# A change to a kernel

A Trainium2 kernel in raw Bass. Each change is traced through the code before it is run; then its result is given, and at the end why.

## The inputs

From the reference program:

~~~python
D_MODEL = 1024
BATCH = 1
SEQ = 512
DEPTH = 2
GRID_W = 64
CTX_LEN = 256
EPS = 1e-6
N_MOD = 6
FNET_GROUPS = 4
FNET_GROUP_DIM = 128
FNET_WIDTH = FNET_GROUPS * FNET_GROUP_DIM
SSD_HEADS = 16
SSD_HEAD_DIM = 64
SSD_INNER = SSD_HEADS * SSD_HEAD_DIM
SSD_GROUPS = 4
SSD_STATE = 128
SSD_CONV = 5
SSD_CHUNK = 128
SSD_CONV_DIM = SSD_INNER + 2 * SSD_GROUPS * SSD_STATE
EVEN_IN = FNET_WIDTH + SSD_INNER + SSD_CONV_DIM + 2 * SSD_HEADS
EVEN_OUT = FNET_WIDTH + SSD_INNER
MLA_HEADS = 16
MLA_NOPE = 64
MLA_ROPE = 32
MLA_QK = MLA_NOPE + MLA_ROPE
MLA_V = 64
MLA_Q_LORA = 384
MLA_KV_LORA = 256
ODD_IN = MLA_Q_LORA + MLA_KV_LORA + MLA_ROPE
ROPE_THETA = 10000.0
Q_BLOCK = 128
PEER_HEADS = 8
PEER_KEYS = 128
PEER_EXPERTS = PEER_KEYS * PEER_KEYS
PEER_QDIM = 256
PEER_TOPK = 16
PEER_TOKEN_BLOCK = 128
kernel_name = "hybrid_fnet_ssd_mla_peer_dit_block"
~~~

The reference program's inputs, by name, type and shape:

~~~text
x: float32 [1, 512, 1024]
c: float32 [1, 1024]
ctx: float32 [1, 256, 1024]
c_ctx: float32 [1024]
l0_w_ada: float32 [1024, 6144]
l0_b_ada: float32 [6144]
l0_norm1: float32 [1024]
l0_w_in: float32 [1024, 3616]
l0_conv_w: float32 [5, 2048]
l0_conv_b: float32 [2048]
l0_dt_bias: float32 [2, 16]
l0_a_log: float32 [2, 16]
l0_d_skip: float32 [2, 16]
l0_ssd_norm: float32 [1024]
l0_w_out: float32 [1536, 1024]
l0_norm2: float32 [1024]
l0_peer_wq: float32 [1024, 2048]
l0_peer_keys: float32 [8, 2, 128, 128]
l0_peer_u: float32 [16384, 1024]
l0_peer_v: float32 [16384, 1024]
l1_w_ada: float32 [1024, 6144]
l1_b_ada: float32 [6144]
l1_norm1: float32 [1024]
l1_w_dqkv: float32 [1024, 672]
l1_q_a_norm: float32 [384]
l1_kv_a_norm: float32 [256]
l1_w_uq: float32 [384, 1536]
l1_w_ukv: float32 [256, 2048]
l1_q_norm: float32 [96]
l1_k_norm: float32 [96]
l1_w_o: float32 [1024, 1024]
l1_norm2: float32 [1024]
l1_peer_wq: float32 [1024, 2048]
l1_peer_keys: float32 [8, 2, 128, 128]
l1_peer_u: float32 [16384, 1024]
l1_peer_v: float32 [16384, 1024]
~~~

## The kernel

This version passes the check below. Parts that the changes do not touch are left out, as marked.

~~~python
from contextlib import ExitStack
import concourse.bass as bass
from concourse import mybir
F32 = mybir.dt.float32
BF16 = mybir.dt.bfloat16
U32 = mybir.dt.uint32
ALU = mybir.AluOpType
ACT = mybir.ActivationFunctionType
AX_X = mybir.AxisListType.X
P = 128
D = 1024
KD = D // P
LAT, CTX = 512, 256
TL, TC = LAT // P, CTX // P
# ... lines 15 to 21 left out
SG, SN = 4, 128
# ... lines 23 to 32 left out
PH, PK, PQ, TOPK = 8, 128, 256, 16
# ... lines 34 to 260 left out
def project_stage(core, d):
# ... lines 262 to 288 left out
    first = [signal(core, f"w_in_first{c}_loaded") for c in range(2)]
    use = {2: (0, 1), 3: (1, 1), 4: (0, 2), 6: (1, 2), 7: (0, 3)}
    plan = {c: (c, first[c], first[c]["base"]) for c in range(2)}
# ... lines 292 to 528 left out
def fourier_stage(core, d):
# ... lines 530 to 545 left out
    with nc.Block() as block:
# ... lines 547 to 551 left out
        def _(pe):
# ... lines 553 to 562 left out
            for n in range(2 * GROUPS):
                g = n // 2
                tiles, first, tb, L = ((TL // 2, 0, cl, LAT), (TC // 2, TL, cc, CTX))[n % 2]
# ... lines 566 to 568 left out
                for odd in range(2):
                    for t in range(tiles):
                        for part in range(2):
                            a = part * L + odd * H
                            i = pe.matmul(core["ps"][:, 4 + n % 4, odd * H:(odd + 1) * H],
                                          uv[:, first + odd * tiles + t, g * 256 + part * P:g * 256 + (part + 1) * P],
                                          tb[:, t, a:a + H],
                                          start=(t == 0 and part == 0), stop=(t == tiles - 1 and part == 1))
# ... lines 577 to 594 left out
def ssd_stage(core, d):
# ... lines 596 to 627 left out
    steps = [(r, t, g) for r in range(2) for t in order[r] for g in range(SG)]
    NS = len(steps)
    assert NS == 6 * KD
    opening = [t == order[r][0] for r, t, _g in steps]
    closing = [t == order[r][-1] for r, t, _g in steps]
# ... lines 633 to 635 left out
    gated_at = {n: steps[n][1] for n in range(SG * TT + SG - 1, NS - 1, SG)}
    groups = [(0, 1), (0, 2), (1, 0), (1, 1), (1, 2)]
    assert len(groups) * (KD + 1) <= NS
# ... lines 639 to 651 left out
    with nc.Block() as block:
# ... lines 653 to 682 left out
        def _(act):
            for n, (r, t, g) in enumerate(steps):
# ... lines 685 to 704 left out
        def _(dve):
            def mask(n):
                r = steps[n][0]
# ... lines 708 to 720 left out
            def add(n):
                r, t, g = steps[n]
# ... lines 723 to 770 left out
        def _(pool):
            for n, (r, t, g) in enumerate(steps):
# ... lines 773 to 782 left out
        def _(pe):
            pe.wait_ge(sl["sem"], sl["base"])
            def front(n):
                r, t, g = steps[n]
# ... lines 787 to 797 left out
            for n, (r, t, g) in enumerate(steps):
# ... lines 799 to 914 left out
def mla_up_stage(core, d):
# ... lines 916 to 954 left out
    with nc.Block() as block:
# ... lines 956 to 1010 left out
        def _(dve):
# ... lines 1012 to 1035 left out
            for n, (q, t, s) in enumerate(items):
                W = QK if q else NOPE
                S, R = ss[:, n % 3, :], rs[:, n % 3, :]
# ... lines 1039 to 1047 left out
                dve.reciprocal(R, R).then_inc(iv["sem"], up(iv))
# ... lines 1049 to 1051 left out
                if not q:
                    dve.tensor_tensor(row[:, :, 0:NOPE], o.rearrange("p (h c) -> p h c", c=P)[:, :, 0:NOPE],
                                      bcast(R, NOPE), ALU.mult).then_inc(rw["sem"], up(rw))
                    dve.tensor_tensor(row[:, :, NOPE:], kr[:, t:t + 1, :].to_broadcast([P, NH, ROPE]),
                                      bcast(R, ROPE), ALU.mult).then_inc(rd["sem"], up(rd))
                    continue
                dve.tensor_tensor(row, o[:, 0:NH * QK].rearrange("p (h c) -> p h c", c=QK), bcast(R, QK),
# ... lines 1059 to 1147 left out
                dve.reciprocal(rc[:, n:n + 1], sm[:, n:n + 1]).then_inc(iv["sem"], up(iv))
                dve.wait_ge(iv["sem"], at(iv, n + 1))
                dve.tensor_scalar(pr[n % 2], pr[n % 2], rc[:, n:n + 1], None, ALU.mult).then_inc(nr["sem"], up(nr))
            def out(m):
                dve.wait_ge(pv["sem"], at(pv, m + 1))
                dve.tensor_copy(ot[:, m // 2, (m % 2) * 2 * P:(m % 2 + 1) * 2 * P],
                                core["ps"][:, 6 + m % 2, 0:2 * P]).then_inc(oo["sem"], up(oo))
            for n in range(N + 5):
                if n < N:
                    peak(n)
                if 1 <= n <= N:
                    normalise(n - 1)
                if n >= 8 and n % 4 == 0:
                    out(n // 4 - 2)
        @block.scalar
        def _(act):
            for n in range(N + 2):
                if n >= 2:
                    u = n - 2
                    m, a, j = u // 4, u // 2 % 2, u % 2
                    act.wait_ge(tr["sem"], at(tr, u + 1))
                    if m >= 2:
                        act.wait_ge(pv["sem"], at(pv, m - 1))
                    act.activation(pt[m % 2][a][:, :, j * P:(j + 1) * P],
                                   pair(core, 4)[:, 0:TOK].rearrange("p (t l) -> p t l", l=P),
                                   ACT.Copy).then_inc(pc["sem"], up(pc))
                if n < N:
                    act.wait_ge(mx["sem"], at(mx, n + 1))
                    if n >= 2:
                        act.wait_ge(tr["sem"], at(tr, n - 1))
                    act.activation(pr[n % 2], pair(core, 2 * (n % 2))[:, 0:TOK], ACT.Exp,
                                   bias=nm[:, n:n + 1], scale=scale,
                                   accum_out=sm[:, n:n + 1]).then_inc(ex["sem"], up(ex))
    close(core)
ROWS = 2 * D
BATCH = 4
NB = TOPK // BATCH
SIDE = PQ // 2
RING = 32
CHA, CH = 17, 25
PEER_MAPS = (
    {"groups": ((0,), (1, 2), (3, 4, 5)), "halves": 3, "w": RO, "g1": L0 + 15360, "g2": L0 + 17408,
     "diag": L0 + 18432, "wq": L0 + 20480, "sc": L0 + 22528, "keys": L0 + 24064,
     "rep": (L0 + 3072, L0 + 5120), "ht": HO,
     "slots": [RO + n * ROWS for n in range(6)] + [L0] + [L0 + 7168 + n * ROWS for n in range(5)]},
    {"groups": ((0,), (1, 2, 3)), "halves": 4, "w": RO + SLOT, "g1": HO + 16384, "g2": HO + 17408,
     "diag": HO + 18432, "wq": XO + TL * D, "sc": HO + 19968, "keys": HO + 21504,
     "rep": (HO + 22528, HO + 24576), "ht": HO + 26624,
     "slots": [HO + n * ROWS for n in range(8)] + [RO + SLOT + n * ROWS for n in range(4)]},
)
PREP_XN, PREP_H, PREP_DN, PREP_JUNK = L0 + 2048, MISC - D, HO + KD * ODD_IN, C_TRI + 448
REP_AT = (1, 2)
QS = 64
NQ = P // QS
PREP_AT = (130, 139, 148, 157, 168)
PREP = 13
def peer_block(core, d, layer, lhs, K):
    nc = core["nc"]
    m = PEER_MAPS[layer]
    groups = m["groups"]
    tiles = sum(len(g) for g in groups)
    steps = tiles * PH
    POS = steps * NB
    events = [(h, g) for g in groups for h in range(PH)]
    E = len(events)
    order = [(h, t) for h, g in events for t in g]
    index = {ht_: c for c, ht_ in enumerate(order)}
# ... lines 1215 to 1237 stand in the diff
    NS = len(slots)
    x = view(core, XO, TT, D)
    rep = [view(core, o, NQ, D) for o in m["rep"]]
    xn = view(core, m["rep"][1], 2, D)
    ht = view(core, m["ht"], KD, tiles * P)
    wcols = [view(core, m["w"] + c * K * 512, K, 512) for c in range(2)]
    conds = 2 if tiles > TL else 1
    g1 = view(core, m["g1"], conds, D)
    g2 = view(core, m["g2"], D)
    diag = view(core, m["diag"], 2, BATCH, QS)
    gated = view(core, m["diag"] + 2 * BATCH * QS, 2, TOPK // 2, QS)
    ident2 = view(core, C_ID2, QS)
    wq = view(core, m["wq"], 2, KD, SIDE)
    sc = view(core, m["sc"], 2, 3, 2 * PK).rearrange("p a b (s k) -> p a b s k", s=2)
    keys = view(core, m["keys"], 2, 2, PK)
    expert = view(core, MISC, RING, TOPK).bitcast(U32)
    gate = view(core, MISC + RING * TOPK, RING, TOPK)
    qb = view(core, MISC + 1600, 384)
    top = [MISC + 2 * RING * TOPK]
    def take(*shape):
        n = 1
        for s in shape:
            n *= s
        v = view(core, top[0], *shape)
        top[0] += n
        return v
    best = take(2, TOPK)
    where = take(2, TOPK).bitcast(U32)
    wheref = take(2, TOPK)
    score = take(TOPK)
    pick = take(TOPK).bitcast(U32)
    halves = take(2, TOPK).bitcast(U32)
    halvesf = take(2, TOPK)
    ef = take(2 * TOPK)
    shifted = take(TOPK)
    raised = take(TOPK)
    total = take(2)
    dots = take(TOPK)
    gel = take(TOPK)
    xg = take(2, 2 * TOPK)
    assert top[0] <= MISC + 1600
    rest = view(core, C_TRI, 2, PK)
    cand2 = view(core, C_TRI + 2 * PK, TOPK, TOPK)
    cand = view(core, C_TRI + 4 * PK, TOPK, TOPK)
    hot = view(core, C_TRI, 2 * TOPK, TOPK)
    iota = view(core, C_IOTA, TOPK)
    flat = lambda v: v.rearrange("p a b -> p (a b)")
    ss = view(core, S_PEER, TT)
    rstd = view(core, S_PEER + 8, TT)
    ss1 = view(core, S_PEER + 16, TT)
    rstd1 = view(core, S_PEER + 24, TT)
    ssl = view(core, S_PEER + 32, TT, 2)
    rstdl = view(core, S_PEER + 44, TT, 2)
    mod = view(core, S_MOD + layer * 96, 6, 2 * KD)
    shift, scale = (mod[:, 3 + n, :].rearrange("p (k c) -> p k c", c=2) for n in range(2))
    mod1 = view(core, S_MOD + 96, 6, 2 * KD)
    shift1, scale1 = (mod1[:, n, :].rearrange("p (k c) -> p k c", c=2) for n in range(2))
    down = view(core, HO, KD, ODD_IN)
    xp = view(core, PREP_XN, D)
    hp = view(core, PREP_H, KD, P)
    dn = view(core, PREP_DN, ODD_IN)
    junk = view(core, PREP_JUNK, QL)
    an = view(core, S_AN, 5)
    kpe = view(core, S_KPE, TT, ROPE)
    qat = view(core, T_O, 3, LAT)
    kvt = view(core, T_O + 3 * LAT, 2, TOK)
    sig = lambda name: signal(core, name)
# ... lines 1305 to 1362 left out
    wq_d = d[f"wq{layer}"].rearrange("p (e k n) -> p e k n", e=2 * PH, k=KD)
    keys_d = d[f"keys{layer}"].rearrange("p (h n) -> p h n", h=PH)
# ... lines 1365 to 1367 left out
    with nc.Block() as block:
        @block.sync
        def _(sp):
            def load_side(e, side):
                sp.dma_start(wq[:, side], wq_d[:, 2 * events[e][0] + side]
                             ).then_inc(wql[side]["sem"], up(wql[side], 16))
# ... lines 1374 to 1389 left out
            for e in range(1, E):
                if layer == 1 and stored < tiles - 1 and query_at.get(e, 0) > NB * PH * (stored + 1) + 4:
# ... lines 1392 to 1400 left out
            if layer == 1:
                for t in range(stored, tiles):
                    store(t)
                sp.wait_ge(st["sem"], at(st, 16 * tiles))
            else:
                sp.wait_ge(qmm["sem"], at(qmm, 2 * E))
                sp.wait_ge(rpt["sem"], at(rpt, NQ * tiles))
# ... lines 1408 to 1411 left out
                sp.wait_ge(free["sem"], at(free, steps * TOPK))
# ... lines 1413 to 1416 left out
                sp.wait_ge(rdy["sem"], at(rdy, steps))
# ... lines 1418 to 1422 left out
        def _(pool):
            for i in range(steps):
                c = index[i % PH, i // PH]
                pool.wait_ge(rdy["sem"], at(rdy, c + 1))
                for k in range(TOPK):
                    u = i * TOPK + k
                    if u < NS:
                        pool.wait_ge(omm["sem"], at(omm, 2 * tiles if layer == 0 or u >= 8 else 0))
                        if layer == 0:
                            pool.wait_ge(oad["sem"], at(oad, 2 * tiles))
# ... lines 1433 to 1438 left out
        def _(pe):
# ... lines 1440 to 1472 left out
            def spread_rows(t, j):
                n = NQ * t + j
                pe.wait_ge(ncl["sem"], at(ncl, tiles if t else 1))
                pe.wait_ge(nch["sem"], at(nch, tiles if t else 1))
# ... lines 1477 to 1495 left out
            def query(e, side):
                h, g = events[e]
                pe.wait_ge(wql[side]["sem"], at(wql[side], 16 * (e + 1)))
                if e:
                    pe.wait_ge(sev["sem"], at(sev, 2 * e - 1 + side))
                pe.wait_ge(ncl["sem"], at(ncl, g[-1] + 1))
                pe.wait_ge(nch["sem"], at(nch, g[-1] + 1))
                for k in range(KD):
                    i = pe.matmul(core["ps"][:, 2 + side, 0:len(g) * P], wq[:, side, k, :],
                                  ht[:, k, g[0] * P:(g[-1] + 1) * P], start=(k == 0), stop=(k == KD - 1))
                i.then_inc(qmm["sem"], up(qmm))
            def scores(e, side):
                g = events[e][1]
                pe.wait_ge(kyl[e % 2]["sem"], at(kyl[e % 2], 16 * (e // 2 + 1)))
                pe.wait_ge(qev["sem"], at(qev, 2 * e + side + 1))
                o = side * P if len(g) == 1 else 0
                for j in range(len(g)):
                    i = pe.matmul(core["ps"][:, 2 + side, j * P:(j + 1) * P], qb[:, o + j * P:o + (j + 1) * P],
                                  keys[:, e % 2, side, :], start=True, stop=True)
                i.then_inc(smm["sem"], up(smm))
            def prepare(u, p):
                if p == 4:
                    pe.wait_ge(prw["sem"], at(prw, 3 * u + 3))
                    if u:
                        pe.wait_ge(plo["sem"], at(plo, u))
                    else:
                        pe.wait_ge(rpo["sem"], at(rpo, NQ * tiles))
                    for k in range(KD):
                        i = pe.transpose(pair(core, 4)[:, k * P:(k + 1) * P], xp[:, k * P:(k + 1) * P],
                                         ident(core))
                    i.then_inc(ptr["sem"], up(ptr))
                if p == 6:
                    if u == 0:
                        pe.wait_ge(dwl["sem"], at(dwl, 32))
                        pe.wait_ge(gtd["sem"], at(gtd, steps))
                    else:
                        pe.wait_ge(plw["sem"], at(plw, 6 * (u - 1) + 1))
                    pe.wait_ge(pcl["sem"], at(pcl, u + 1))
                    pe.wait_ge(pch["sem"], at(pch, u + 1))
                    for a, b in ((0, 512), (512, ODD_IN)):
                        for k in range(KD):
                            i = pe.matmul(pair(core, 6)[:, a:b], hp[:, k, :], down[:, k, a:b],
                                          start=(k == 0), stop=(k == KD - 1))
                    i.then_inc(pmm["sem"], up(pmm))
                if p == 11:
                    pe.wait_ge(plw["sem"], at(plw, 6 * u + 6))
                    pe.wait_ge(pcl["sem"], at(pcl, u + 1))
                    pe.wait_ge(pch["sem"], at(pch, u + 1))
                    for k in range(5):
                        if k < 3 and u >= TL:
                            continue
                        i = pe.transpose(pair(core, 4)[:, k * P:(k + 1) * P], dn[:, k * P:(k + 1) * P], ident(core))
                    i.then_inc(plt["sem"], up(plt))
            if layer == 0:
                project(0, 0)
                gate_turn(1)
                gate_turn(2)
                project(0, 1)
                gate_turn(3)
                gate_turn(4)
                project(1, 0, 0, K // 2)
                gate_turn(5)
                project(1, 0, K // 2, K)
            else:
                project(0, 0)
                project(0, 1)
                project(1, 0)
            turn_rows(0)
            project(1, 1, 0, 2)
            if layer == 0:
                pe.wait_ge(gca["sem"], at(gca, TT - 1))
                pe.wait_ge(gcv["sem"], at(gcv, TT - 1))
            query(0, 0)
            query(0, 1)
            project(1, 1, 2, 3)
            scores(0, 0)
            scores(0, 1)
            project(1, 1, 3, K)
            spread_rows(0, 0)
            project(2, 0, 0, K // 2)
            spread_rows(0, 1)
            spread_choice(0)
            project(2, 0, K // 2, K)
            turn_rows(1)
            project(2, 1, 0, 2)
            query(1, 0)
            query(1, 1)
            project(2, 1, 2, 3)
# ... lines 1584 to 1595 stand in the diff
                if g == 0:
                    pe.wait_ge(oad["sem"], at(oad, 2 * tiles))
                elif g % (NB * PH) == 0:
                    pe.wait_ge(rd["sem"], at(rd, i // PH))
                for n in range(2 * BATCH):
                    c, k = n // NQ % 2, n // (2 * NQ) * NQ + n % NQ
                    j = k % NQ
                    v = slots[(g * BATCH + k) % NS]
                    mm = pe.matmul(core["ps"][QS * j:QS * j + QS, c, :], diag[:, g % 2, k, :],
                                   v[:, D + c * 512:D + (c + 1) * 512],
                                   start=(g % (NB * PH) == 0 and k < NQ),
# ... lines 1607 to 1618 stand in the diff
                if g % (NB * PH) in REP_AT and g // (NB * PH) + 1 < tiles:
                    spread_rows(g // (NB * PH) + 1, REP_AT.index(g % (NB * PH)))
                if g - 2 in event_at:
                    scores(event_at[g - 2], 1)
                if g - 1 in event_at:
                    scores(event_at[g - 1], 0)
                    query(event_at[g - 1], 1)
                if g in event_at:
                    query(event_at[g], 0)
                for u, p in preps(g):
                    prepare(u, p)
            if layer == 0:
                for p in range(PREP):
                    prepare(TT - 1, p)
        @block.scalar
        def _(act):
            def squares(t):
                act.wait_ge(oad["sem"], at(oad, 2 * t + 2))
                if t >= 2:
                    act.wait_ge(ntr["sem"], at(ntr, t - 1))
                act.activation(xn[:, t % 2, :], x[:, t, :], ACT.Square,
                               accum_out=ss[:, t:t + 1]).then_inc(nsq["sem"], up(nsq))
            def root(t):
                act.wait_ge(nrw["sem"], at(nrw, 3 * t + 1))
                act.activation(rstd[:, t:t + 1], ss[:, t:t + 1], ACT.Sqrt).then_inc(nro["sem"], up(nro))
            def low_columns(t):
                c = 0 if t < TL else 1
                act.wait_ge(ntr["sem"], at(ntr, t + 1))
                for k in range(KD // 2):
                    i = act.activation(ht[:, k, t * P:(t + 1) * P], pair(core, 4)[:, k * P:(k + 1) * P],
                                       ACT.Identity, bias=shift[:, k, c:c + 1], scale=scale[:, k, c:c + 1])
                i.then_inc(ncl["sem"], up(ncl))
            def query_out(e, side):
                n = len(events[e][1]) * P
                o = side * P if n == P else 0
                act.wait_ge(qmm["sem"], at(qmm, 2 * e + side + 1))
                if n == P:
                    if e:
                        act.wait_ge(smm["sem"], at(smm, 2 * e))
                elif 2 * e + side:
                    act.wait_ge(smm["sem"], at(smm, 2 * e + side))
                act.activation(qb[:, o:o + n], core["ps"][:, 2 + side, 0:n],
                               ACT.Copy).then_inc(qev["sem"], up(qev))
            def scores_out(e, side):
                g = events[e][1]
                act.wait_ge(smm["sem"], at(smm, 2 * e + side + 1))
                if e >= 2:
                    act.wait_ge(cho["sem"], at(cho, CH * last[e - 2] + CHA))
                act.activation(sc[:, e % 2, 0:len(g), side, :],
                               core["ps"][:, 2 + side, 0:len(g) * P].rearrange("p (t k) -> p t k", k=PK),
                               ACT.Copy).then_inc(sev["sem"], up(sev))
            def rows_spread(t, j):
                act.wait_ge(rpt["sem"], at(rpt, NQ * t + j + 1))
                act.activation(rep[t % 2][:, j, :], pair(core, 4), ACT.Copy).then_inc(rpo["sem"], up(rpo))
            def softmax(c):
                act.wait_ge(cho["sem"], at(cho, CH * c + CHA))
                act.activation(raised, shifted, ACT.Exp, accum_out=total[:, 0:1]).then_inc(exd["sem"], up(exd))
            def prepare(u, p):
                if p == 0:
                    act.wait_ge(rd["sem"], at(rd, u + 1))
                    if u:
                        act.wait_ge(ptr["sem"], at(ptr, u))
                    act.activation(xp, x[:, u, :], ACT.Square,
                                   accum_out=ss1[:, u:u + 1]).then_inc(psq["sem"], up(psq))
                if p == 2:
                    act.wait_ge(prw["sem"], at(prw, 3 * u + 1))
                    act.activation(rstd1[:, u:u + 1], ss1[:, u:u + 1], ACT.Sqrt).then_inc(pro["sem"], up(pro))
                if p == 5:
                    c = 0 if u < TL else 1
                    act.wait_ge(ptr["sem"], at(ptr, u + 1))
                    if u:
                        act.wait_ge(pmm["sem"], at(pmm, u))
                    for k in range(KD // 2):
                        i = act.activation(hp[:, k, :], pair(core, 4)[:, k * P:(k + 1) * P], ACT.Identity,
                                           bias=shift1[:, k, c:c + 1], scale=scale1[:, k, c:c + 1])
                    i.then_inc(pcl["sem"], up(pcl))
                if p == 7:
                    act.wait_ge(plw["sem"], at(plw, 6 * u + 1))
                    for j, (a, b) in enumerate(((0, QL), (QL, QL + KVL))):
                        if u or j:
                            act.wait_ge(plq["sem"], plq["total"])
                        act.activation(junk[:, 0:b - a], dn[:, a:b], ACT.Square,
                                       accum_out=ssl[:, u, j:j + 1]).then_inc(plq["sem"], up(plq))
                if p == 9:
                    act.wait_ge(plw["sem"], at(plw, 6 * u + 3))
                    act.activation(rstdl[:, u, :], ssl[:, u, :], ACT.Sqrt).then_inc(plr["sem"], up(plr))
                if p == 12:
                    act.wait_ge(plt["sem"], at(plt, u + 1))
                    act.wait_ge(dwl["sem"], at(dwl, 32))
                    for k in range(5):
                        if k < 3 and u >= TL:
                            continue
                        o = qat[:, k, u * P:(u + 1) * P] if k < 3 else kvt[:, k - 3, u * P:(u + 1) * P]
                        i = act.activation(o, pair(core, 4)[:, k * P:(k + 1) * P], ACT.Copy, scale=an[:, k:k + 1])
                    i.then_inc(plo["sem"], up(plo))
            def answer(e):
                for side in range(2):
                    query_out(e, side)
                for side in range(2):
                    scores_out(e, side)
            def gate_low(t):
                act.wait_ge(gtr["sem"], at(gtr, t))
                for k in range(KD // 2):
                    i = act.activation(gms[:, k, t * P:(t + 1) * P],
                                       pair(core, 2 + 4 * (t % 2))[:, k * P:(k + 1) * P], ACT.Copy,
                                       scale=gain[:, k:k + 1])
                i.then_inc(gca["sem"], up(gca))
            if layer == 0:
                for t in range(1, TT - 1):
                    gate_low(t)
            squares(0)
            root(0)
            if layer == 0:
                gate_low(TT - 1)
            low_columns(0)
            answer(0)
            rows_spread(0, 0)
            softmax(0)
            rows_spread(0, 1)
            squares(1)
            root(1)
            low_columns(1)
            answer(1)
            softmax(1)
            def diagonals(g):
                i, b = g // NB, g % NB
                s = slice(b * BATCH, (b + 1) * BATCH)
                act.wait_ge(dot["sem"], at(dot, BATCH * (g + 1)))
                act.activation(gel[:, s], dots[:, s], ACT.Gelu).then_inc(gl["sem"], up(gl))
                if g >= 2:
                    act.wait_ge(free["sem"], at(free, BATCH * (g - 1)))
                act.wait_ge(gid["sem"], at(gid, g // 2 + 1))
                act.wait_ge(gl["sem"], at(gl, g + 1))
                for j in range(BATCH):
                    ins = act.activation(diag[:, g % 2, j, :], gated[:, b // 2, b % 2 * BATCH + j, :], ACT.Copy,
# ... lines 1754 to 1774 stand in the diff
                    scores_out(event_at[g - 3], 1)
                if g - 2 in event_at:
                    scores_out(event_at[g - 2], 0)
                    query_out(event_at[g - 2], 1)
                if g - 1 in event_at:
                    query_out(event_at[g - 1], 0)
                for u, p in preps(g):
                    prepare(u, p)
            if layer == 0:
                for p in range(PREP):
                    prepare(TT - 1, p)
        @block.vector
        def _(dve):
            def gate_out(t, c):
                s = slice(c * 512, (c + 1) * 512)
                bank = core["ps"][:, c, :]
                dve.wait_ge(omm["sem"], at(omm, 2 * t + c + 1))
                dve.tensor_tensor(bank, bank, g1[:, 0 if t < TL else 1, s], ALU.mult).then_inc(ogd["sem"], up(ogd))
                dve.wait_ge(ogd["sem"], at(ogd, 2 * t + c + 1))
                dve.tensor_tensor(x[:, t, s], x[:, t, s], bank, ALU.add).then_inc(oad["sem"], up(oad))
            def norm_rows(t):
                dve.wait_ge(nsq["sem"], at(nsq, t + 1))
                dve.tensor_scalar(ss[:, t:t + 1], ss[:, t:t + 1], 1.0 / D, EPS, ALU.mult,
                                  ALU.add).then_inc(nrw["sem"], up(nrw))
                dve.wait_ge(nro["sem"], at(nro, t + 1))
                dve.reciprocal(rstd[:, t:t + 1], rstd[:, t:t + 1]).then_inc(nrw["sem"], up(nrw))
                dve.wait_ge(nrw["sem"], at(nrw, 3 * t + 2))
                dve.tensor_scalar(xn[:, t % 2, :], x[:, t, :], rstd[:, t:t + 1], None,
                                  ALU.mult).then_inc(nrw["sem"], up(nrw))
            def high_columns(t):
                c = 0 if t < TL else 1
                dve.wait_ge(ntr["sem"], at(ntr, t + 1))
                for k in range(KD // 2, KD):
                    i = dve.tensor_scalar(ht[:, k, t * P:(t + 1) * P], pair(core, 4)[:, k * P:(k + 1) * P],
                                          scale[:, k, c:c + 1], shift[:, k, c:c + 1], ALU.mult, ALU.add)
                i.then_inc(nch["sem"], up(nch))
            def choose_a(c):
                e = event_of[c]
                cur = sc[:, e % 2, c - first[e], :, :]
                done = at(cho, CH * c)
                dve.wait_ge(sev["sem"], at(sev, 2 * e + 2))
                for s in range(2):
                    dve.max(best[:, s, 0:8], cur[:, s, :]).then_inc(cho["sem"], up(cho))
                dve.wait_ge(cho["sem"], done + 2)
                for s in range(2):
                    dve.max_index(where[:, s, 0:8], best[:, s, 0:8], cur[:, s, :]).then_inc(cho["sem"], up(cho))
                    dve.match_replace(rest[:, s, :], best[:, s, 0:8], cur[:, s, :],
                                      LOWEST).then_inc(cho["sem"], up(cho))
                dve.wait_ge(cho["sem"], done + 6)
                for s in range(2):
                    dve.max(best[:, s, 8:16], rest[:, s, :]).then_inc(cho["sem"], up(cho))
                dve.wait_ge(cho["sem"], done + 8)
                for s in range(2):
                    dve.max_index(where[:, s, 8:16], best[:, s, 8:16], rest[:, s, :]).then_inc(cho["sem"], up(cho))
                dve.tensor_tensor(cand, bcast(best[:, 0, :], TOPK),
                                  best[:, 1:2, :].to_broadcast([P, TOPK, TOPK]), ALU.add).then_inc(cho["sem"], up(cho))
                dve.wait_ge(cho["sem"], done + 11)
                dve.max(score[:, 0:8], flat(cand)).then_inc(cho["sem"], up(cho))
                dve.wait_ge(cho["sem"], done + 12)
                dve.max_index(pick[:, 0:8], score[:, 0:8], flat(cand)).then_inc(cho["sem"], up(cho))
                dve.match_replace(flat(cand2), score[:, 0:8], flat(cand), LOWEST).then_inc(cho["sem"], up(cho))
                dve.wait_ge(cho["sem"], done + 14)
                dve.max(score[:, 8:16], flat(cand2)).then_inc(cho["sem"], up(cho))
                dve.wait_ge(cho["sem"], done + 15)
                dve.max_index(pick[:, 8:16], score[:, 8:16], flat(cand2)).then_inc(cho["sem"], up(cho))
                dve.tensor_scalar(shifted, score, score[:, 0:1], None, ALU.subtract).then_inc(cho["sem"], up(cho))
            def choose_b(c):
# ... lines 1842 to 1877 left out
            def gate_identity(n):
                i = n // 2
                c = index[i % PH, i // PH]
# ... lines 1881 to 1886 left out
            def dot_batch(g):
                i = g // NB
                for k in range((g % NB) * BATCH, (g % NB + 1) * BATCH):
                    use, s = divmod(i * TOPK + k, NS)
                    dve.wait_ge(land[s]["sem"], at(land[s], 16 * (use + 1)))
                    if i % PH == 0 and k < NQ:
                        dve.wait_ge(rpo["sem"], at(rpo, NQ * (i // PH) + k + 1))
                    u = slots[s][:, 0:D]
                    dve.tensor_tensor_reduce(u, u, rep[i // PH % 2][:, k % NQ, :], 1.0, 0.0, ALU.mult, ALU.add,
                                             dots[:, k:k + 1]).then_inc(dot["sem"], up(dot))
            def add_tile(t):
                dve.wait_ge(free["sem"], at(free, PH * TOPK * (t + 1)))
# ... lines 1899 to 1917 left out
                        dve.wait_ge(pmm["sem"], at(pmm, u))
                    for k in range(KD // 2, KD):
                        i = dve.tensor_scalar(hp[:, k, :], pair(core, 4)[:, k * P:(k + 1) * P],
                                              scale1[:, k, c:c + 1], shift1[:, k, c:c + 1], ALU.mult, ALU.add)
                    i.then_inc(pch["sem"], up(pch))
                if p == 7:
                    dve.wait_ge(pmm["sem"], at(pmm, u + 1))
                    if u:
                        dve.wait_ge(plt["sem"], at(plt, u))
                    dve.tensor_copy(dn, pair(core, 6)[:, 0:ODD_IN]).then_inc(plw["sem"], up(plw))
                if p == 8:
                    dve.wait_ge(plq["sem"], at(plq, 2 * u + 2))
                    for j, n in enumerate((QL, KVL)):
                        dve.tensor_scalar(ssl[:, u, j:j + 1], ssl[:, u, j:j + 1], 1.0 / n, EPS, ALU.mult,
                                          ALU.add).then_inc(plw["sem"], up(plw))
                if p == 10:
                    dve.wait_ge(plr["sem"], at(plr, u + 1))
                    dve.reciprocal(rstdl[:, u, :], rstdl[:, u, :]).then_inc(plw["sem"], up(plw))
                    dve.tensor_copy(kpe[:, u, :], dn[:, QL + KVL:ODD_IN])
                    dve.wait_ge(plw["sem"], at(plw, 6 * u + 4))
                    for j, (a, b) in enumerate(((0, QL), (QL, QL + KVL))):
                        dve.tensor_scalar(dn[:, a:b], dn[:, a:b], rstdl[:, u, j:j + 1], None,
                                          ALU.mult).then_inc(plw["sem"], up(plw))
            def gate_scale(t):
                yt = gy[:, t, :].rearrange("p (g c) -> p g c", c=GW)
                dve.tensor_tensor(yt, yt, bcast(grs[:, t * SG:(t + 1) * SG], GW), ALU.mult).then_inc(gsc["sem"], up(gsc))
            def gate_high(t):
                dve.wait_ge(gtr["sem"], at(gtr, t))
                for k in range(KD // 2, KD):
                    i = dve.tensor_scalar(gms[:, k, t * P:(t + 1) * P],
                                          pair(core, 2 + 4 * (t % 2))[:, k * P:(k + 1) * P],
                                          gain[:, k:k + 1], None, ALU.mult)
                i.then_inc(gcv["sem"], up(gcv))
            if layer == 0:
                for t in range(1, TT):
                    gate_scale(t)
                gate_high(1)
                gate_high(2)
            dve.wait_ge(gr["sem"], at(gr, 16 * conds))
            gate_out(0, 0)
            if layer == 0:
                gate_high(3)
                gate_high(4)
            gate_out(0, 1)
            norm_rows(0)
            if layer == 0:
                gate_high(5)
            gate_out(1, 0)
            high_columns(0)
            choose_a(0)
            choose_b(0)
            gate_out(1, 1)
            choice_out(0)
            norm_rows(1)
            gate_out(2, 0)
            high_columns(1)
            choose_a(1)
            gate_out(2, 1)
            choose_b(1)
            for t in range(3, tiles):
                norm_rows(t - 1)
                if layer == 0:
                    gate_out(t, 0)
                high_columns(t - 1)
                if t == 3:
                    choice_out(1)
                if layer == 1:
                    gate_identity(0)
# ... lines 1986 to 2000 stand in the diff
                    gate_identity(g // 2 + 1)
                if half_at(g):
                    c, part = half_at(g)
                    if part == 0:
                        choose_a(c)
                    else:
                        choose_b(c)
                if g == 0:
                    high_columns(tiles - 1)
                if g and g % (NB * PH) == 0:
                    add_tile(g // (NB * PH) - 1)
                for u, p in preps(g):
                    prepare(u, p)
            add_tile(tiles - 1)
            if layer == 0:
                for p in range(PREP):
                    prepare(TT - 1, p)
    close(core)
def program(nc, d, stages):
    with ExitStack() as ctx:
        core = {"nc": nc, "ctx": ctx, "signals": {}, "gates": d["gates"],
                "sb": ctx.enter_context(nc.sbuf_tensor("arena", [P, WORDS], F32)),
                "ps": ctx.enter_context(nc.psum_tensor("banks", [P, 8, 512], F32))}
        core["ring"] = [signal(core, f"ring_slot{s}_loaded") for s in range(3)]
        if "ada0" in stages:
            front_stage(core, d)
        if "mix0" in stages:
            project_stage(core, d)
            fourier_stage(core, d)
            ssd_stage(core, d)
            gate_stage(core, d)
            ft = view(core, FT_O, GROUPS, TOK)
            ms = view(core, BC_O, KD, TOK)
            col = lambda k, t: (ft[:, k, t * P:(t + 1) * P] if k < GROUPS
                                else ms[:, k - GROUPS, t * P:(t + 1) * P])
            peer_block(core, d, 0, col, EVEN_OUT // P)
        if "mix1" in stages:
            mla_up_stage(core, d)
            attention_stage(core, d)
        if "peer1" in stages:
            ot = view(core, OT_O, KD, LAT)
            peer_block(core, d, 1, lambda k, t: ot[:, k, t * P:(t + 1) * P], KD)
ALL = ("ada0", "mix0", "mix1", "peer1")
def shape_constants():
    import numpy as np
    const = np.zeros((P, C_WORDS), np.float32)
    const[:, C_ID:C_ID + P] = np.eye(P)
    k, l = np.meshgrid(np.arange(P), np.arange(P), indexing="ij")
    const[:, C_TRI:C_TRI + P] = k <= l
    const[:, C_TRI + P:C_TRI + 2 * P] = k >= l
    pick = np.arange(P)[:, None] % 8 == np.arange(8)[None, :]
    const_bf = (pick.astype(np.float32).view(np.uint32) >> 16).astype(np.uint16).view(np.float32)
    const[:, C_ONE:C_ONE + P] = 1
    def dft(n, sign):
        a = 2 * np.pi * ((np.arange(n)[:, None] * np.arange(n)[None, :]) % n) / n
        return np.concatenate([np.cos(a), sign * np.sin(a)], 1) / np.sqrt(n)
    def folded(n):
        return dft(n, -1.0).reshape(n, 2, n // 2, 2)[:n // 2].transpose(0, 1, 3, 2).reshape(n // 2, 2 * n)
    const[:, C_DFT:C_DFT + 2 * P] = dft(GDIM, 1.0)
    const[:, C_IOTA:C_IOTA + TOPK] = np.arange(TOPK)
    rows, cols = np.repeat(np.arange(LAT // 64), 64), np.arange(LAT) % 64
    inv = (np.float32(10000.0) ** (-np.arange(0, 16, 2, dtype=np.float32) / np.float32(16))).astype(np.float32)
    ang = np.concatenate([rows[:, None].astype(np.float32) * inv, cols[:, None].astype(np.float32) * inv], 1)
    rope = np.stack([np.cos(ang), np.sin(ang)], 0).astype(np.float32)
    rope = rope.reshape(2, TL, P, 16).transpose(2, 0, 1, 3).reshape(P, 2 * TL * 16)
    const[:, C_ID2:C_ID2 + 64] = np.tile(np.eye(64), (2, 1))
    return {"const": const, "const_bf": const_bf, "dft_lat": folded(LAT).astype(np.float32),
            "dft_ctx": folded(CTX).astype(np.float32), "rope": np.ascontiguousarray(rope)}
def kernel(**inputs):
# ... lines 2070 to 2079 left out
    for i in range(2):
        arrays[f"l{i}_w_ada"] = a[f"l{i}_w_ada"]
        w = a[f"l{i}_peer_wq"].reshape(KD, P, 2 * PH, SIDE)
        arrays[f"wq{i}"] = w.transpose(1, 2, 0, 3).reshape(P, 2 * PH * D)
        arrays[f"keys{i}"] = a[f"l{i}_peer_keys"].transpose(3, 0, 1, 2).reshape(P, 2 * PH * PK)
# ... lines 2085 to 2111 left out
~~~

## The check

Each version is built for the chip and then run in the instruction-level simulator with its race detector on. The run must end, and the outputs must be finite and agree with the reference within bounds. A version can fail by a data race, a semaphore race, a deadlock, NaN or inf, wrong values, a read of memory that it has not written, or a refusal by the build. The simulator fills memory that was never written with NaN and refuses most reads of bytes that still belong to an earlier tile.

## Change 1, to the kernel above

~~~diff
--- before.py
+++ after.py
@@ -1215,23 +1215,23 @@
     first = [index[h, g[0]] for h, g in events]
     last = [index[h, g[-1]] for h, g in events]
     event_of = {c: e for e in range(E) for c in range(first[e], last[e] + 1)}
-    EARLY, AHEAD = 2, 6
+    EARLY, AHEAD = 2, 4
     R = m["halves"]
     def half_at(g):
-        n = R * (g // NB) + g % NB
-        if g < 0 or g % NB >= R or n // 2 + EARLY >= steps:
+        n = R * ((g - 1) // NB) + (g - 1) % NB
+        if g < 1 or (g - 1) % NB >= R or n // 2 + EARLY >= steps:
             return None
         return n // 2 + EARLY, n % 2
     chosen_at = {half_at(g): g for g in range(POS) if half_at(g)}
     query_at = {}
     for e in range(AHEAD, E):
-        query_at[e] = max(chosen_at[first[e], 0] - 5, query_at.get(e - 1, AHEAD - EARLY - 2) + 2)
+        query_at[e] = max(chosen_at[first[e], 0] - 5, query_at.get(e - 1, -1) + 2)
     for e in range(AHEAD, E):
         assert query_at[e] + 4 <= chosen_at[first[e], 0]
         assert last[e - 2] < EARLY or chosen_at[last[e - 2], 0] <= query_at[e] + 2
     for c in range(EARLY, steps):
         h, t = order[c]
-        assert chosen_at[c, 1] <= NB * (PH * t + h) - 5
+        assert chosen_at[c, 1] <= NB * (PH * t + h) - 4
         assert c < RING or NB * (PH * order[c - RING][1] + order[c - RING][0] + 1) <= chosen_at[c, 0]
     event_at = {g: e for e, g in query_at.items()}
     slots = [view(core, o, ROWS) for o in m["slots"]]
@@ -1584,12 +1584,21 @@
             scores(1, 0)
             scores(1, 1)
             project(2, 1, 3, K)
+            def ask(e):
+                for side in range(2):
+                    query(e, side)
+                for side in range(2):
+                    scores(e, side)
+            if layer == 1:
+                ask(2)
             for t in range(3, tiles):
                 project(t, 0)
                 turn_rows(t - 1)
                 if t == 3:
                     spread_choice(1)
                 project(t, 1)
+            if layer == 0:
+                ask(2)
             for g in range(POS):
                 i = g // NB
                 pe.wait_ge(dg["sem"], at(dg, g + 1))
@@ -1607,12 +1616,8 @@
                                    stop=(g % (NB * PH) == NB * PH - 1 and k >= BATCH - NQ))
                     if c == 1:
                         mm.then_inc(free["sem"], up(free))
-                if g + EARLY < AHEAD:
-                    for side in range(2):
-                        query(g + EARLY, side)
-                    for side in range(2):
-                        scores(g + EARLY, side)
                 if g == 0:
+                    ask(3)
                     turn_rows(tiles - 1)
                 if half_at(g) and half_at(g)[1] == 1:
                     spread_choice(half_at(g)[0])
@@ -1754,21 +1759,25 @@
                                          scale=gel[:, b * BATCH + j:b * BATCH + j + 1])
                 ins.then_inc(dg["sem"], up(dg))
             for t in range(2, tiles):
+                if layer == 1 and t == 2:
+                    answer(2)
                 if layer == 1 and t == tiles - 1:
                     diagonals(0)
                 squares(t)
                 root(t)
                 if t < tiles - 1:
                     low_columns(t)
+            if layer == 0:
+                answer(2)
             for g in range(POS):
                 if layer == 0 or g:
                     diagonals(g)
-                if g + EARLY < AHEAD:
-                    answer(g + EARLY)
+                if half_at(g - 1) and half_at(g - 1)[1] == 0:
+                    softmax(half_at(g - 1)[0])
+                if g == 0:
+                    answer(3)
                 if g == 0:
                     low_columns(tiles - 1)
-                if half_at(g) and half_at(g)[1] == 0:
-                    softmax(half_at(g)[0])
                 if (g - 1) % (NB * PH) in REP_AT and (g - 1) // (NB * PH) + 1 < tiles:
                     rows_spread((g - 1) // (NB * PH) + 1, REP_AT.index((g - 1) % (NB * PH)))
                 if g - 3 in event_at:
@@ -1986,15 +1995,12 @@
                     dot_batch(0)
                     gate_out(t, 0)
                 gate_out(t, 1)
+            norm_rows(tiles - 1)
             if layer == 0:
                 gate_identity(0)
             for g in range(POS):
-                if layer == 0 and g == 0:
-                    dot_batch(0)
-                if g != 1:
-                    dot_batch(g if g else 1)
-                if g == 0:
-                    norm_rows(tiles - 1)
+                if layer == 0 or g:
+                    dot_batch(g)
                 if half_at(g - 1) and half_at(g - 1)[1] == 1:
                     choice_out(half_at(g - 1)[0])
                 if g % 2 == 1 and g + 1 < POS:
~~~

### Trace

1. Hunks in order, no judgement.
 - Schedule: `AHEAD` 6→4, `half_at` shifted by one, `query_at` seed changed, margin `- 5`→`- 4`.
 - PE prologue: `ask(2)` before `project(3, 0)` in layer 1, after all projects in layer 0. Banks 2 and 3; `qmm`, `smm`.
 - PE loop: asks for events 2..5 replaced by `ask(3)` at g=0.
 - ACT: `answer(2)` in the prologue, `answer(3)` at g=0, `softmax` one iteration after its choose_a.
 - DVE: `norm_rows(tiles - 1)` before the loop (`xn`, `nsq`, `nrw`, `nro`); `dot_batch(1)` now at g=1.

2. Do the build-time asserts hold in layer 1 (R=4, steps=32)? (c,0) is at g=2c-3 and (c,1) at 2c-2. The seed gives query_at[4]=max(5-5, -1+2)=1. Then e=5: max(2,3)=3; e=6: 5; e=7: 7; e=8: max(8,9)=9; e=9: first=11, chosen 19, 14; then 20, 26, 32, 38. `query_at[e] + 4 <=` reads 5<=5, 7<=7, 9<=9, 11<=11, 13<=13, and 18<=19 onward. The `last[e-2]` assert gives 1<=3, 3<=5, 5<=7, 7<=9, 9<=11, 11<=16, 17<=22. The margin assert is tightest at c=29 (h=7, t=1): 56<=60-4. It holds with equality; c=26 gives 50<=52 and c=2 gives 2<=4.

3. Layer 0 (R=3, steps=48): n=2(c-2)+part, g=4(n//3)+n%3+1. (4,0) is at 6, so query_at[4]=1; e=5: max(4,3)=4; e=6: 6; e=7: 9; e=8: 12; e=9: 17; e=16: 54; e=17: 62. `last[e-2]`: 1<=3, 3<=6, 6<=8, 9<=11, 11<=14, then c=26 at 65<=72. Margin: c=22 at 55<=56, c=45 at 117<=120. Ring reuse: c=47 overwrites c=15, consumed by 4*20=80, chosen at 121. All asserts pass, and no two events share a g.

4. Can `ask(2)` in layer 1 close a cycle? `query(2,0)` waits sev 3 and `query(2,1)` sev 4, both from `answer(1)`. ACT then runs `softmax(1)`, waiting cho 25+17=42 from `choose_a(1)`. DVE reaches that after `gate_out(2,0)` (omm 5, `project(2,0)` already issued) and `high_columns(1)` (ntr 2, already issued). ACT then enters `answer(2)`: qmm 5, smm 4, and `scores_out` waits cho 17, choose_a(0). Nothing there needs `project(3,0)`. `squares(2)` follows and waits oad 6 from `gate_out(2,1)`, which needs omm 6, issued before `ask(2)`. `turn_rows(2)` and `spread_choice(1)` come later on PE. The chain drains.

5. Does early event 2 overwrite live data? `sc[:, 0]` is guarded by cho 17, after choose_a(0)'s readers. `qb` is guarded by `smm >= 2*e`. Bank 2 is guarded by sev 3, bank 3 by sev 4, and `scores(2,side)` by qev 5 and 6. Loads are waited through `wql` 48 and `kyl[0]` 32. The SP refill waits (lines 1392 to 1400) are left out; their counts belong to event numbers, whose order is unchanged.

6. Layer 0: after t=5 PE runs `ask(2)`. ACT does `squares(5)`, `root(5)`, then `answer(2)`. `root(5)` waits nrw 16 from `norm_rows(5)`, and DVE runs that right after `gate_out(5, 1)`. `norm_rows(5)` waits nsq 6, and `squares(5)` waits oad 12. No operation there waits on event 2.

7. Is `xn` still safe with the earlier norm? In layer 1, `norm_rows(3)` writes `xn[:, 1]` after nsq 4; `squares(3)` waited `ntr` 2, so the turn of tile 1 is finished. `diagonals(0)` precedes `squares(3)` on ACT and needs dot 4 and gid 1, both issued by DVE before `gate_out(3,0)`. `xn` aliases `rep[1]`, first written by `rows_spread(1,0)` at ACT g=2, behind `spread_rows`' ncl and nch waits for all tiles. Those come after ntr of the last tile.

8. g=0: PE waits dg 1 and oad, does the matmuls, then `ask(3)`: sev 5, sev 6, qev 7, qev 8. ACT does `answer(3)`: qmm 7, smm 6, qmm 8, smm 7 and 8, cho 42. All are available. `turn_rows(last)` follows, then `low_columns` and DVE's `high_columns`. DVE at g=1 runs `dot_batch(1)`, `gate_identity(1)` and `choose_a(2)` (sev 6, issued). ACT `diagonals(1)` gets dot 8 and gid 1.

9. Does the delayed softmax hang `choose_b`? Middle trip g=2: DVE `dot_batch(2)`, then `choose_b(2)`. Its body is left out; suppose it needs exd. ACT g=2 runs `diagonals(2)`: dot 12 issued, free 4 from PE g=0, gid 2 from DVE g=1. Then comes `softmax(2)`. Before it, ACT g=1 has only `diagonals(1)`; neither waits on `choose_b(2)`. In general ACT's g-1 work needs PE up to g-2 plus DVE up to g-1. With R=3 the skip case (3,0) at g=3, (3,1) at g=5 puts softmax at g=4, still earlier. `softmax(c+1)` rewrites `raised` only after cho passes CH*(c+1)+CHA, past choose_b(c)'s increments.

10. Events two apart, layer 1: PE g=3 runs `scores(4,1)` (qev 10, ACT g=3), then `query(5,0)` (sev 9, ACT g=3 `scores_out(4,0)`, fed by PE g=2). PE g=4 runs `scores(5,0)` (qev 11, ACT g=4), then `query(5,1)` (sev 10, ACT g=4 from PE g=3). ACT g=4 `scores_out(4,1)` has smm 10, cho 67 from DVE g=1. DVE g=5 `choose_a(4)` waits sev 10. At the width change, `query(8,0)` at g=9 waits sev 15, and `query_out(8,0)` waits smm 16 from PE g=9's `scores(7,1)`. No cycle, and `qb` is drained.

11. The tightest gate: c=29, choose_b g=56, `choice_out` g=57, `gate_identity(30)` g=59, `dot_batch(60)`. If `choice_out` publishes rdy, as its place suggests, Pool's rdy 30 is met before DVE needs the rows. The exact line is left out.

12. `dots` reuse: batch 4 overwrites batch 0's columns with no gelu wait. Twelve slots mean batch 4 needs slots freed by batch 1, whose matmul waited dg 2, after `gelu(0)`. Moving `dot_batch(1)` later weakens nothing.

13. Layer 0 tail: the last choose_b is n=91, g=122, with choice_out at 123. `PREP_AT` starts at 130, and `prepare(0,6)` waits `gtd` steps. `rows_spread(5,1)` at g=131 precedes the `rpo` wait in `prepare(0,4)`, if preps adds p to `PREP_AT`; that function is left out.

14. Weighing: asserts hold with equality in places, every moved wait has an earlier producer, and no unordered access was found. The riskiest access is `answer(2)` writing `sc[:, 0]` during the layer 1 prologue; `act.wait_ge(cho["sem"], at(cho, CH * last[e - 2] + CHA))` closes it. The remaining risk lies in left-out waits of `spread_choice` and SP. The forecast is a pass.

Verdict before the run: it passes the check (chance of passing: 85 in 100).

### Result

The version passed the check. It also gave the right result on a Trainium2 chip.

## Why change 1 passed

A near version deadlocked:

~~~text
DeadlockException: Deadlock detected!
simulate(): machine quiescent with 20 timeline(s) still parked — deadlock:
  core 0 I-20254: parked on SemWait { wait: SyncWait { sync_type: semaphore, id: 187, ant_name: Some("peer_query_done"), wait_mode: sem_ge_imm, wait_value: Some(55), wait_reg: None }, receive_overhead_ns: 0 }
  core 0 I-20371: parked on SemWait { wait: SyncWait { sync_type: semaphore, id: 178, ant_name: Some("out_product_done"), wait_mode: sem_ge_imm, wait_value: Some(20), wait_reg: None }, receive_overhead_ns: 8 }
[cut]
~~~

From that version to this one:

~~~diff
--- before.py
+++ after.py
@@ -1760,6 +1760,7 @@
                 ins.then_inc(dg["sem"], up(dg))
             for t in range(2, tiles):
+                if layer == 1 and t == 2:
+                    answer(2)
                 if layer == 1 and t == tiles - 1:
-                    answer(2)
                     diagonals(0)
                 squares(t)
~~~

The tightest place is layer 1's opening. PE now runs `ask(2)` before `project(3, 0)` and `turn_rows(2)`, and `scores(2, 0)` waits qev 5, which only `answer(2)` on ACT raises. With `answer(2)` first in the `t == 2` trip, its outside producers stand ahead of any wait on it: `query(2, 0)`, `query(2, 1)`, `scores(1, 1)` and `choose_a(0)`. `scores(2, 0)` and `scores(2, 1)` then follow from its own `query_out` calls. PE then goes on to `turn_rows(2)`.

The near version put `answer(2)` in the `t == tiles - 1` trip, which is t=3. ACT first met `low_columns(2)`, which waits ntr 3 from `turn_rows(2)`. PE stood before that in `scores(2, 0)`, so each waited on the other.

The printed part of the message does not name this pair, but it fits. Layer 0 has 24 events, so `peer_query_done` at 55 is likely 48 + 7. That is a waiter for query 7 while only six exist, the last being `query(2, 1)`. `out_product_done` at 20 is likely 12 + 8, the unissued last product of tile 3.

The deciding rule comes from the code: waits on in-order engine streams must not form a circle.

The trace in hindsight. The forecast was right. Step 4 decided it: it followed ACT from `softmax(1)` into `answer(2)`, showed that nothing there needs `project(3, 0)`, and placed `turn_rows(2)` later on PE. It did not say that `low_columns(2)` would have closed the circle.

Recounted: layer 1 asks at 1, 3, 5, 7, 9, 14; the margins 56<=56 and 55<=56; cho 42 and 67.

Steps 5, 9, 11 and 13 lean on left-out lines (SP refills, the body of `choose_b`, `choice_out`, `preps`). For the simulated run the pass settles the doubts about them; the chip run gave the right result, which alone does not prove that no race exists.

To carry over. When a query and its answer are moved earlier on two engines, list every wait that stands before the answer on its engine, and check that none is met only by work the asking engine issues after its own wait for that answer.
